# A change to a kernel

A Trainium2 kernel in raw Bass. Each change is traced through the code before it is run; then its result is given, and at the end why.

## The inputs

From the reference program:

~~~python
D_MODEL = 1024
BATCH = 1
SEQ = 256
DEPTH = 2
N_MIXERS = 2
N_LRU = (DEPTH + 1) // 2
N_FOX = DEPTH // 2
D_RNN = D_MODEL
LRU_BLOCKS = 16
LRU_BLOCK_DIM = D_RNN // LRU_BLOCKS
CONV_WIDTH = 4
LRU_C = 8.0
N_HEADS = 16
HEAD_DIM = D_MODEL // N_HEADS
Q_BLOCK = 128
D_FF = 4 * D_MODEL
EPS = 1e-6
NEG_INF = -1e30
DEPTH_2 = 1
SB_WIDTH = D_MODEL // 2
SB_HEAD_DIM = 64
SB_HEADS = SB_WIDTH // SB_HEAD_DIM
SB_BLOCK = 128
HGRN_WIDTH = D_MODEL // 2
HGRN_HEAD_DIM = 128
HGRN_HEADS = HGRN_WIDTH // HGRN_HEAD_DIM
HGRN_CHUNK = 64
N_EXPERTS = 32
TOP_K = 4
D_FF_2 = D_MODEL
SWIGLU_ALPHA = 1.702
SWIGLU_LIMIT = 7.0
EXPERT_BLOCK = 128
DEEPNORM_ALPHA = (2 * DEPTH_2) ** 0.25
DEEPNORM_BETA = (8 * DEPTH_2) ** -0.25
LN_EPS = 1e-5
RMS_EPS = 1e-6
IN_SPLITS = (SB_WIDTH, SB_WIDTH, SB_WIDTH, HGRN_WIDTH, HGRN_WIDTH, HGRN_WIDTH, HGRN_WIDTH, D_MODEL, D_MODEL)
IN_WIDTH = sum(IN_SPLITS)
_drawn_inputs = setup_inputs
def setup_inputs(seed=0):
    out = dict(first_inputs(seed))
    for name, value in second_inputs(seed + 1).items():
        if name != "x":
            out[name + "_2"] = value
    return out
def setup_inputs(seed=0):
    import zlib
    import numpy as np
    out = dict(_drawn_inputs(seed))
    spreads = {}
    factors = {'mix_norm': 3.349,
     'lru_b_r': 3.881,
     'lru_b_i': 2.952,
     'fox_q_gain': 8.0,
     'fox_k_gain': 7.45,
     'hgrn_lb_logits_2': 28.173,
     'hgrn_norm_g_2': 29.556,
     'router_b_2': 16.643,
     'expert_b_up_2': 26.175,
     'expert_b_down_2': 8.0,
     'ln2_b_2': 2.738}
    for name, (base, spread) in spreads.items():
        noise = np.random.default_rng([zlib.crc32(name.encode()), seed]).standard_normal(out[name].shape)
        drawn = base * np.exp(spread * noise) if base else spread * noise
        out[name] = __import__('jax').numpy.asarray(drawn.astype(out[name].dtype))
    for name, factor in factors.items():
        out[name] = (out[name] * factor).astype(out[name].dtype)
    return out
~~~

## The kernel

This version passes the check below. Parts that the changes do not touch are left out, as marked.

~~~python
from contextlib import ExitStack
import concourse.bass as bass
import concourse.mybir as mybir
F32 = mybir.dt.float32
F32R = mybir.dt.float32r
I32 = mybir.dt.int32
U32 = mybir.dt.uint32
ALU = mybir.AluOpType
ACT = mybir.ActivationFunctionType
AX = mybir.AxisListType
P = 128
T = 256
TT = T // P
D = 1024
KD = D // P
NH, HD = 16, 64
SBH, SBW = 8, 512
HGH, HGD, HGW = 4, 128, 512
NE, TOPK = 32, 4
SLOTS = 64
# ... lines 21 to 31 left out
GRIFFIN, MLP, FOX, HYBRID, PANELS = 0, (6, 30), 22, 46, 61
class Steps:
    def __init__(self, sem):
        self.sem, self.n = sem, 0
# ... lines 36 to 40 left out
class Events:
    def __init__(self, nc, ctx):
        sem = lambda name: ctx.enter_context(nc.semaphore(name))
# ... lines 44 to 46 left out
        self.consumed = sem("panels_consumed")
# ... lines 48 to 84 left out
        self.moe_zeroed, self.moe_const = sem("moe_zeroed"), sem("moe_const")
# ... lines 86 to 88 left out
        self.gate_ready, self.gate_T, self.gT_copied = sem("gate_ready"), sem("gate_T"), sem("gate_T_copied")
        self.bias_products = sem("bias_products")
# ... lines 91 to 101 stand in the diff
def flat(t):
    return t.rearrange("p a b -> p (a b)")
class Kernel:
    def __init__(self, nc, ctx, a, out):
        self.nc, self.ctx, self.a, self.out = nc, ctx, a, out
        self.s = Events(nc, ctx)
        sem = lambda name: Steps(ctx.enter_context(nc.semaphore(name)))
        self.dve, self.act, self.pool = sem("dve_step"), sem("act_step"), sem("pool_step")
# ... lines 110 to 115 left out
        self.rows = self.sb("param_rows", [P, P])
        self.ident = self.sb("ident", [P, P])
        self.ones = self.sb("ones", [P, P])
        self.before = self.sb("before", [P, P])
        self.after_ = self.sb("after_", [P, P])
        self.cols = self.sb("param_cols", [P, P])
        self.xn = self.sb("normed", [P, TT, D])
        self.ring_ctx = ExitStack()
        self.ring = self.sb("panel_ring", [P, RING, PANEL], ctx=self.ring_ctx)
    def sb(self, name, shape, dt=F32, ctx=None):
        self.made = self.made + 1
        return (ctx or self.ctx).enter_context(self.nc.sbuf_tensor(f"{name}_{self.made}", shape, dt))
    def ps(self, name, shape, dt=F32):
        return self.ctx.enter_context(self.nc.psum_tensor(name, shape, dt))
# ... lines 130 to 134 left out
    COLS = {"mix": 0, "mlp": 16, "conv_w": 32, "conv_b": 64, "b_r": 72, "b_i": 80, "lam": 88, "lb": 96,
            "q_gain": 104, "k_gain": 105}
    def col(self, name, n, skip=0):
        at = self.COLS[name] + skip
        return self.cols[:, at:at + n]
SMALL_LOADS = 12
def setup_pool(k):
    G, s, pool = k.nc.gpsimd, k.s, k.pool
    G.memset(k.rows[:], 0.0).then_inc(s.const_built, 1)
    G.memset(k.ident[:], 0.0).then_inc(*pool.step())
    G.memset(k.ones[:], 1.0).then_inc(*pool.step())
    G.wait_ge(*pool.last())
    G.affine_select(out=k.ident[:], in_=k.ident[:], compare_op=ALU.not_equal, fill=1.0, base=0,
                    pattern=[[-1, P]], channel_multiplier=1).then_inc(s.const_built, 1)
    G.affine_select(out=k.before[:], in_=k.ones[:], compare_op=ALU.is_gt, fill=0.0, base=0,
                    pattern=[[1, P]], channel_multiplier=-1).then_inc(s.const_built, 1)
    G.affine_select(out=k.after_[:], in_=k.ones[:], compare_op=ALU.is_gt, fill=0.0, base=0,
                    pattern=[[-1, P]], channel_multiplier=1).then_inc(s.const_built, 1)
def setup_act(k):
    A, s, a, rows = k.nc.scalar, k.s, k.a, k.rows
    for tt in range(TT):
        A.dma_start(k.x[:, tt, :], a["x"][0, tt * P:(tt + 1) * P, :]).then_inc(s.x_loaded, 16)
    A.wait_ge(s.const_built, 1)
    A.dma_start(rows[0:16, :], a["mix_norm"].rearrange("l (c p) -> (l c) p", p=P)).then_inc(s.small, 16)
    A.dma_start(rows[16:32, :], a["mlp_norm"].rearrange("l (c p) -> (l c) p", p=P)).then_inc(s.small, 16)
    A.dma_start(rows[32:64, :], a["lru_conv_w"][0].rearrange("l (c p) -> (l c) p", p=P)).then_inc(s.small, 16)
    A.dma_start(rows[64:72, :], a["lru_conv_b"][0].rearrange("(c p) -> c p", p=P)).then_inc(s.small, 16)
    A.dma_start(rows[72:80, :], a["lru_b_r"][0].rearrange("(c n) p -> c (n p)", n=2)).then_inc(s.small, 16)
    A.dma_start(rows[80:88, :], a["lru_b_i"][0].rearrange("(c n) p -> c (n p)", n=2)).then_inc(s.small, 16)
    A.dma_start(rows[88:96, :], a["lru_lambda"][0].rearrange("(c p) -> c p", p=P)).then_inc(s.small, 16)
    A.dma_start(rows[96:104, :], a["hgrn_lb_logits_2"].rearrange("l (c p) -> (l c) p", p=P)).then_inc(s.small, 16)
    for i, name in enumerate(("fox_q_gain", "fox_k_gain")):
        for half in range(2):
            A.dma_start(rows[104 + i:105 + i, half * HD:(half + 1) * HD], a[name]).then_inc(s.small, 16)
def setup_pe(k):
    M, s = k.nc.tensor, k.s
# ... lines 171 to 174 left out
    V, s = k.nc.vector, k.s
# ... lines 176 to 178 left out
def weights_sp(k):
    S, s, a = k.nc.sync, k.s, k.a
    cols = lambda w, j: (w[:, j * 512:(j + 1) * 512].rearrange("(k p) n -> p k n", p=P), KD)
    rows = lambda w, j: (w[j * 512:(j + 1) * 512, :].rearrange("(k p) n -> p k n", p=P), 4)
# ... lines 183 to 205 left out
def rms_act(k, r):
    A, s, st, xn = k.nc.scalar, k.s, k.rms_stats, xn_of(k)
    for g, tiles in enumerate(GROUPS[r]):
        for tt in tiles:
            A.wait_ge(*x_ready(k, r, tt))
            A.activation(xn[:, tt, :], k.x[:, tt, :], ACT.Square, accum_out=st[:, 0, tt:tt + 1]).then_inc(s.squared, 1)
        at = slice(tiles[0], tiles[-1] + 1)
# ... lines 213 to 223 left out
def rms_dve(k, r, gain):
    V, s, dve, st, xn = k.nc.vector, k.s, k.dve, k.rms_stats, xn_of(k)
    for g, tiles in enumerate(GROUPS[r]):
        at = slice(tiles[0], tiles[-1] + 1)
# ... lines 228 to 234 left out
        for tt in tiles:
            V.wait_ge(*x_ready(k, r, tt))
            V.tensor_scalar(xn[:, tt, :], k.x[:, tt, :], st[:, 2, tt:tt + 1], None, ALU.mult).then_inc(s.normed, 1)
        for tt in tiles:
# ... lines 239 to 243 left out
def rms_pe(k, r):
    M, s, xn = k.nc.tensor, k.s, xn_of(k)
    for tt in range(TT):
# ... lines 247 to 255 left out
    M, w, out = k.nc.tensor, k.panel(p, KD), by_four(ps)
# ... lines 257 to 262 left out
    M, w = k.nc.tensor, k.panel(p, KD)
    M.wait_ge(*arrived(k, p))
    for tt in range(TT):
# ... lines 266 to 269 left out
    M, s, w = k.nc.tensor, k.s, k.panel(p, 4)
# ... lines 271 to 274 left out
    for c, tt in steps:
        for half in range(2):
# ... lines 277 to 282 left out
    V, s = k.nc.vector, k.s
    for tt in range(TT):
# ... lines 285 to 291 left out
        sb = lambda n, shape: k.sb(n, shape, ctx=c)
        self.gate = sb("gate", [P, KD, T])
# ... lines 294 to 303 left out
    G, s = k.nc.gpsimd, k.s
# ... lines 305 to 307 left out
    M, s = k.nc.tensor, k.s
# ... lines 309 to 331 left out
    A, s, a, act = k.nc.scalar, k.s, k.a, k.act
# ... lines 333 to 335 left out
        for half in range(2):
# ... lines 337 to 342 left out
    A.activation(u, u, ACT.Exp, scale=-1.0).then_inc(s.lam_exp, 1)
    for j in range(2):
        h4 = slice(4 * j, 4 * j + 4)
        for n, (ps, to, bias) in enumerate(((g.r_ps, g.ra, "b_r"), (g.i_ps, g.ib, "b_i"))):
# ... lines 347 to 360 left out
    V, s, dve = k.nc.vector, k.s, k.dve
# ... lines 362 to 373 left out
    for odd in (13, 11, 9, 7, 5, 3, 1):
# ... lines 375 to 432 left out
class MlpTiles:
    def __init__(self, k, c):
        part = lambda name, n: [k.sb(f"{name}_{p}", [P, n], F32R, ctx=c) for p in ("high", "low")]
# ... lines 436 to 445 left out
def mlp_dve(k, layer, t):
    V, s = k.nc.vector, k.s
# ... lines 448 to 450 left out
    def split(i):
        n = 32 * layer + i
        view, p = mlp_part(k, layer, i)
        to = lambda v: v.rearrange("p (a b) -> p a b", b=view.shape[2])
# ... lines 455 to 462 left out
    def activation(j):
        n = 8 * layer + j
        V.wait_ge(s.a_high, n + 1)
        if j >= 2:
            V.wait_ge(s.part_done, 32 * layer + 8 * (j // 2))
        V.tensor_tensor(t.a[j % 2][1][:], t.sq[j % 2][:], t.a[j % 2][0][:].bitcast(F32), ALU.subtract).then_inc(s.a_low, 1)
# ... lines 469 to 480 left out
    for tt in range(TT):
        V.tensor_copy(k.x[:, tt, :], flat(k.psA[:, 2 * tt:2 * tt + 2, :])).then_inc(s.x_updated, 1)
def mlp_act(k, layer, t):
    A, s = k.nc.scalar, k.s
# ... lines 485 to 487 left out
    def high(i):
# ... lines 489 to 497 left out
        to = t.w[i % 2][0][:].rearrange("p (a b) -> p a b", b=view.shape[2])
        A.activation(to, view, ACT.Copy).then_inc(s.w_high, 1)
    def activation(j):
        n = 8 * layer + j
        A.wait_ge(s.part_done, 32 * layer + 8 * (j // 2) + 2 * (j % 2) + 2)
        if j:
            A.wait_ge(s.u_squared, n)
        A.activation(t.relu[:], flat(k.psB[j % 2][:]), ACT.Relu).then_inc(s.u_read, 1)
        A.wait_ge(s.u_read, n + 1)
        if j >= 2:
            A.wait_ge(s.a_low, n - 1)
        A.activation(t.sq[j % 2][:], t.relu[:], ACT.Square).then_inc(s.u_squared, 1)
        A.wait_ge(s.u_squared, n + 1)
        if j >= 2:
            A.wait_ge(s.part_done, 32 * layer + 8 * (j // 2))
        A.activation(t.a[j % 2][0][:], t.sq[j % 2][:], ACT.Copy).then_inc(s.a_high, 1)
# ... lines 514 to 525 left out
def mlp_pe(k, layer, t):
    M, s = k.nc.tensor, k.s
    M.wait_ge(s.x_updated, 4 * layer + 2)
    for tt in range(TT):
        for half in range(2):
# ... lines 531 to 534 left out
    for i in range(32):
# ... lines 536 to 551 left out
        else:
# ... lines 553 to 555 left out
            at = [v[:].rearrange("p (k t) -> p k t", t=T) for v in t.a[j - 2]]
# ... lines 557 to 567 left out
        sb = lambda n, shape: k.sb(n, shape, ctx=c)
# ... lines 569 to 585 left out
    G, s, pool = k.nc.gpsimd, k.s, k.pool
# ... lines 587 to 592 left out
    G.affine_select(out=f.c_sel[:], in_=f.c_sel[:], compare_op=ALU.not_equal, fill=-1.0, base=0,
                    pattern=[[-1, NH], [0, P]], channel_multiplier=1).then_inc(s.fox_masks, 1)
    for at in (0, 2 * P):
        G.affine_select(out=f.mask[:, at:at + P], in_=f.mask[:, at:at + P], compare_op=ALU.is_ge, fill=NEG, base=0,
                        pattern=[[-1, P]], channel_multiplier=1).then_inc(s.fox_masks, 1)
# ... lines 598 to 600 left out
        for tt in range(TT):
# ... lines 602 to 604 left out
    M = k.nc.tensor
# ... lines 606 to 610 left out
        last = M.matmul(out[:, g, 1, :], pT[:, g, 2 * P:3 * P], vh[:, 1, :], start=False, stop=True)
    return last
def fox_pe(k, f):
    M, s = k.nc.tensor, k.s
# ... lines 615 to 621 left out
        last = M.matmul(k.psA[0:NH, 0, 0:T], f.wf[:, c, :], k.hT[:, c, :], start=(c == 0), stop=(c == KD - 1))
# ... lines 623 to 637 left out
    for g in range(PAIRS + 2):
        if g < PAIRS:
            S = k.psA[:, 2 * (g % 2):2 * (g % 2) + 2, :]
# ... lines 641 to 668 left out
def fox_act(k, f):
    A, s, a, act = k.nc.scalar, k.s, k.a, k.act
# ... lines 671 to 692 left out
    for g in range(PAIRS + 1):
# ... lines 694 to 697 left out
        if g < PAIRS:
            sc = f.score[g % 2]
            A.wait_ge(s.maxed, g + 1)
            for i, h in enumerate((2 * g, 2 * g + 1)):
                for j, cols in enumerate((slice(0, P), slice(P, 3 * P))):
                    last = A.activation(sc[:, i, cols], sc[:, i, cols], ACT.Exp, bias=f.nm[:, h, j:j + 1],
                                        accum_out=f.den[:, h, j:j + 1])
            last.then_inc(s.softmaxed, 1)
def fox_dve(k, f):
    V, s, dve = k.nc.vector, k.s, k.dve
    V.tensor_scalar(f.gain8[:], k.col("q_gain", 1), HD ** -0.5, None, ALU.mult).then_inc(*dve.step())
    for j in range(4):
        part = f.nat[j // 2][:, :, (j % 2) * 512:(j % 2) * 512 + 512]
# ... lines 711 to 736 left out
    for g in range(4):
# ... lines 738 to 741 left out
        else:
            for half in range(2):
                rows = slice(64 * half, 64 * half + 64)
                to = f.kTz[rows, 2 * c0 + half:2 * c0 + 8:2, :]
# ... lines 746 to 748 left out
    for g in range(PAIRS + 2):
        if g >= 2:
# ... lines 751 to 756 left out
            to = f.nat[0][:, :, 2 * q * HD:(2 * q + 2) * HD].rearrange("p t (h d) -> p h t d", d=HD)
            V.tensor_tensor(to, out[:, 0:2], f.den[:, hs, :].unsqueeze(3).to_broadcast([P, 2, 2, HD]),
                            ALU.mult).then_inc(s.values_read, 1)
        if g < PAIRS:
            S, sc, hs = k.psA[:, 2 * (g % 2):2 * (g % 2) + 2, :], f.score[g % 2], slice(2 * g, 2 * g + 2)
# ... lines 762 to 774 left out
        sb = lambda n, shape: k.sb(n, shape, ctx=c)
# ... lines 776 to 797 left out
        sb = lambda n, shape: k.sb(n, shape, ctx=c)
# ... lines 799 to 801 left out
        self.S = sb("hg_scores", [P, HGH * TT, P])
# ... lines 803 to 807 left out
    G, s, pool = k.nc.gpsimd, k.s, k.pool
# ... lines 809 to 815 left out
    G.affine_select(out=h.mask[:, 0:T], in_=h.mask[:, 0:T], compare_op=ALU.is_gt, fill=0.0, base=0,
                    pattern=[[1, T]], channel_multiplier=-1).then_inc(*pool.step())
    G.affine_select(out=h.mask[:, T:], in_=h.mask[:, T:], compare_op=ALU.is_gt, fill=0.0, base=0,
                    pattern=[[1, P]], channel_multiplier=-1).then_inc(*pool.step())
# ... lines 820 to 832 left out
    G, s = k.nc.gpsimd, k.s
# ... lines 834 to 841 left out
    M, s = k.nc.tensor, k.s
# ... lines 843 to 884 left out
        j, tt = n // 2, n % 2
# ... lines 886 to 904 left out
        last = M.matmul(out[:, n, :], kv[:, n, :], qv[:, n, :], start=True, stop=True)
# ... lines 906 to 920 left out
        last = M.matmul(k.psB[1][:, 0, hd * P:(hd + 1) * P], v.K[1][:, hd, 0:P], v.Q[1][:, hd, P:], start=True, stop=True)
# ... lines 922 to 929 left out
        last = M.matmul(k.psB[1][:, 1, cols], v.S[:, 2 * hd + 1, :], h.hv[:, 1, cols], start=False, stop=True)
# ... lines 931 to 947 left out
    A, s, act = k.nc.scalar, k.s, k.act
# ... lines 949 to 1020 left out
def hybrid_dve(k, h, t, v):
    V, s, dve, lb = k.nc.vector, k.s, k.dve, h.lb
# ... lines 1023 to 1055 left out
    def stick_out(g):
        out = k.psA[:, 0, :].rearrange("p (h t d) -> p h t d", t=TT, d=HD)
        V.wait_ge(s.stick_o, g + 1)
        to = h.o_sb[:, :, 256 * g:256 * g + 256].rearrange("p t (h d) -> p h t d", d=HD)
# ... lines 1060 to 1062 left out
    for half in range(2):
        rows = slice(64 * half, 64 * half + 64)
# ... lines 1065 to 1114 left out
    for l in range(LEVELS):
# ... lines 1116 to 1121 left out
        V.copy_predicated(v.S[:], mk, level_out(k.psB[l % 2])).then_inc(s.level_read, 1)
# ... lines 1123 to 1145 left out
    psf = flat(k.psA[:])
    g2 = [h.gates[:, i].rearrange("p t n -> p (t n)") for i in range(2)]
    V.wait_ge(s.consumed, HYBRID + 12)
# ... lines 1149 to 1151 left out
    V.wait_ge(s.consumed, HYBRID + 13)
# ... lines 1153 to 1159 left out
    for tt in range(TT):
        if tt == 0:
            V.wait_ge(s.out_first, 5)
        else:
            V.wait_ge(s.consumed, PANELS)
        V.scalar_tensor_tensor(k.x[:, tt, :], k.x[:, tt, :], ALPHA, flat(k.psA[:, 2 * tt:2 * tt + 2, :]),
                               ALU.mult, ALU.add).then_inc(s.x_updated, 1)
class MoeTiles:
    def __init__(self, k):
        sb = k.sb
        self.ln1 = sb("ln_params", [P, 2, D])
        self.ln = [self.ln1, flat(k.hT[:]).rearrange("p (i n) -> p i n", i=2)]
# ... lines 1172 to 1174 left out
        self.gate = sb("gate_of_token", [P, TT, NE + 1])
        self.brow = sb("b_up", [P, 512])
        self.brow_of = sb("b_up_selector", [P, SLOTS])
        self.same = sb("same_mod_32", [P, NE + 1])
# ... lines 1179 to 1188 stand in the diff
        self.XR, self.XT = k.psB[1][:, 0, :], k.psB[1][:, 1, :]
        self.rw = sb("router_w", [P, KD, NE])
# ... lines 1191 to 1199 left out
        self.st = sb("router_stats", [P, TT, 2])
        self.sel = sb("chosen", [P, TT, NE])
# ... lines 1202 to 1214 stand in the diff
    return k.ring[:, EXPERT_SLOTS[odd][j], :].rearrange("p (k n) -> p k n", k=2 if j < 4 else 4)
LATE_MOE, BIASES = 112 + 64, 16 * (SMALL_LOADS + 5)
def moe_pool(k, m):
    nc, G, s = k.nc, k.nc.gpsimd, k.s
# ... lines 1219 to 1221 left out
    for c in range(4):
        G.wait_ge(s.moe_zeroed, 2 + c)
        G.affine_select(out=m.same[:, 0:NE], in_=m.same[:, 0:NE], compare_op=ALU.not_equal, fill=1.0, base=-NE * c,
                        pattern=[[-1, NE]], channel_multiplier=1).then_inc(s.moe_zeroed, 1)
    G.iota(m.iota[:], pattern=[[1, T]], base=0, channel_multiplier=0, allow_small_or_imprecise_dtypes=True)
# ... lines 1227 to 1241 stand in the diff
                G.wait_ge(*extra_step(s, "pe", e, EXTRAS, EXTRA["pe"]))
                G.sem_inc(s.released, 6)
# ... lines 1244 to 1246 left out
    A, s, w = k.nc.scalar, k.s, m.ln_work[n]
    A.wait_ge(s.ln_var, n + 1)
    A.activation(w[:, 1], w[:, 0], ACT.Sqrt).then_inc(s.ln_root, 1)
def layer_norm_dve(k, m, n, x):
    V, s, dve = k.nc.vector, k.s, k.dve
    bn, mv, w, gain, bias = m.bn[n], m.mv[n], m.ln_work[n], m.ln[n][:, 0, :], m.ln[n][:, 1, :]
    for tt in range(TT):
# ... lines 1254 to 1256 left out
    for tt in range(TT):
# ... lines 1258 to 1264 left out
    for tt in range(TT):
        V.scalar_tensor_tensor(x[:, tt, :], x[:, tt, :], mv[:, tt, 0:1], gain, ALU.subtract, ALU.mult).then_inc(*dve.step())
    V.wait_ge(s.ln_root, n + 1)
    V.wait_ge(s.ln_var, n + 1)
    V.reciprocal(w[:, 1], w[:, 1]).then_inc(*dve.step())
    V.wait_ge(*dve.last())
# ... lines 1271 to 1284 stand in the diff
    sem = {"pe": s.extra_pe, "dve": s.extra_dve, "act": s.extra_act}[engine]
    return sem, (n - steps) + i * steps + e * (EXTRAS * steps)
def extra_passes(E, s, e, tokens, engine, one_pass):
    own = extra_step(s, engine, e, 1, 1)[0]
    with E.If(tokens > SLOTS):
        wait_for_expert(E, s, e)
        E.sem_inc(s.settled, 1)
        with E.Fori(1, EXTRAS + 1) as i:
            with E.If(tokens > i * SLOTS):
                one_pass(i)
                for other in EXTRA:
                    E.wait_ge(*extra_step(s, other, e, i, EXTRA[other]))
                E.sem_inc(s.settled, 1)
            with E.Else():
                E.sem_inc(own, EXTRA[engine])
    with E.Else():
        E.sem_inc(own, EXTRAS * EXTRA[engine])
def moe_pe(k, m):
    nc, M, s = k.nc, k.nc.tensor, k.s
    def gather():
        for tt in range(TT):
            last = halves(m.XR, m.one_hot[:, tt, :], [k.x[:, tt, c:c + 512] for c in (0, 512)],
                          start=(tt == 0), stop=(tt == TT - 1))
        return last
    def transpose_rows():
        for n in range(4):
# ... lines 1311 to 1327 stand in the diff
        return M.matmul(ps[SLOTS:P], lhsT, rhs[1], **flags)
    def up_bias():
        for c in range(4):
            rows, half = slice(NE * c, NE * (c + 1)), slice(SLOTS * (c // 2), SLOTS * (c // 2 + 1))
            M.matmul(m.U[half, c % 2, :], m.brow_of[rows, :], m.brow[rows, :], start=True, stop=False)
    def up_panel(inp, odd, j):
        panel = expert_panel(k, odd, j)
        for r in range(2):
            for q in range(2):
                last = halves(m.U[:, q, :], inp[:, (2 * j + r) % 4, (2 * j + r) // 4, :],
                              [panel[:, r, c:c + 512] for c in (512 * q, D + 512 * q)],
                              start=False, stop=(j == 3 and r == 1))
        return last
    def down_panel(odd, j):
        panel = expert_panel(k, odd, 4 + j)
        for r in range(4):
            c = 4 * j + r
            last = halves(m.DN, m.actT[:, r, j * SLOTS:(j + 1) * SLOTS],
                          [panel[:, r, c0:c0 + 512] for c0 in (0, 512)], start=(c == 0), stop=(c == KD - 1))
        return last
# ... lines 1348 to 1354 stand in the diff
        transpose_pe(k, k.x, 4 * g, 4, k.psB[g], k.ident[:])
    W = k.psA
    M.wait_ge(s.nat_evicted, 12)
    M.wait_ge(s.late, LATE_MOE)
    for tt in range(TT):
# ... lines 1360 to 1363 left out
    M.matmul(W[:, 2, 0:NE], k.before[:], m.sel[:, 0], start=True, stop=True)
    M.matmul(W[:, 3, 0:NE], k.ones[:], m.sel[:, 0], start=True, stop=False)
# ... lines 1366 to 1372 stand in the diff
    M.wait_ge(s.rows_copied, 1)
    transpose_rows().then_inc(s.rows_T, 1)
    M.wait_ge(s.gate_ready, 1)
    for tt in range(TT):
        last = M.transpose(m.S[0:NE, 0, tt * P:(tt + 1) * P], m.gate[:, tt, 0:NE], k.ident[:])
# ... lines 1378 to 1380 left out
    for tt, ps in enumerate((m.S, k.psA[:, 2:4, :])):
        for half in range(2):
            last = M.matmul(ps[:, half, :], m.gT[:, tt * P:(tt + 1) * P], m.bdown[:, half * 512:(half + 1) * 512],
                            start=True, stop=True)
        last.then_inc(s.bias_products, 1)
    M.wait_ge(s.moe_const, 1)
    M.wait_ge(s.counted, 1)
    M.sem_inc(s.settled, 1)
    def expert(e, odd, pair):
        def panel_in(j):
            rounds = pair * 2 + odd if j >= 2 else pair
            M.wait_ge(s.expert_in[EXPERT_SLOTS[odd][j]], rounds * 16 + 16)
        def dense():
            M.wait_ge(s.gather_copied, 1 + e)
            M.wait_ge(s.u_taken, 1 + e)
            M.wait_ge(s.selected, 1 + e)
            up_bias()
            for j in range(3):
# ... lines 1399 to 1425 stand in the diff
            dve_step = lambda n: extra_step(s, "dve", e, i, n)
            act_step = lambda n: extra_step(s, "act", e, i, n)
            M.wait_ge(*dve_step(2))
            gather().then_inc(s.extra_pe, 1)
            M.wait_ge(*act_step(1))
            transpose_rows().then_inc(s.extra_pe, 1)
            M.wait_ge(*dve_step(3))
            M.wait_ge(*act_step(2))
            up_bias()
            up_panel(m.xg_x, odd, 0)
            up_panel(m.xg_x, odd, 1).then_inc(s.extra_pe, 1)
# ... lines 1437 to 1459 stand in the diff
def moe_act(k, m):
    nc, A, s, a = k.nc, k.nc.scalar, k.s, k.a
# ... lines 1462 to 1475 left out
    for tt in range(TT):
# ... lines 1477 to 1483 stand in the diff
    A.wait_ge(s.rows_T, 1)
    A.activation(m.xg[:], m.xT, ACT.Copy).then_inc(s.gather_copied, 1)
    A.wait_ge(s.moe_const, 1)
    A.wait_ge(s.counted, 1)
    A.sem_inc(s.settled, 1)
    with A.Fori(0, NE) as e:
        tokens = nc.values_load(m.cnt[0:1, bass.ds(e, 1)], min_val=0, max_val=T, engines=[A.engine])
        A.wait_ge(s.glu_made, 1 + e)
        A.activation(m.sig, m.glu, ACT.Sigmoid, scale=SWIGLU_ALPHA).then_inc(s.sig_done, 1)
# ... lines 1493 to 1508 stand in the diff
            A.activation(m.xrows[:], m.XR, ACT.Copy).then_inc(s.extra_act, 1)
            A.wait_ge(*pe_step(2))
            A.activation(m.xg_x[:], m.xT, ACT.Copy).then_inc(s.extra_act, 1)
            A.wait_ge(*extra_step(s, "dve", e, i, 4))
            A.activation(m.sig, m.glu, ACT.Sigmoid, scale=SWIGLU_ALPHA).then_inc(s.extra_act, 1)
# ... lines 1514 to 1522 stand in the diff
    nc, V, s, dve = k.nc, k.nc.vector, k.s, k.dve
# ... lines 1524 to 1533 left out
    for tt in range(TT):
        V.max(m.top[:, tt, :], m.logit[:, tt, :]).then_inc(*dve.step())
    V.wait_ge(*dve.last())
    for tt in range(TT):
# ... lines 1538 to 1542 left out
    V.wait_ge(s.moe_const, 1)
    numbers = m.iota[:, 0:NE].unsqueeze(1).to_broadcast([P, TOPK, NE])
    for tt in range(TT):
# ... lines 1546 to 1550 left out
    V.scalar_tensor_tensor(m.slot[:, :, 0:NE], W[:, 2:4, 0:NE], 1.0, m.sel[:], ALU.add, ALU.mult).then_inc(*dve.step())
    V.wait_ge(*dve.last())
# ... lines 1553 to 1559 stand in the diff
        for tt in range(TT):
            if gated:
                yield V.tensor_scalar(out[:, tt, :].rearrange("p (h s) -> p h s", h=2),
                                      ids.unsqueeze(1).to_broadcast([P, 2, SLOTS]), m.slot[:, tt, bass.ds(e, 1)],
                                      m.gate[:, tt, bass.ds(e, 1)], ALU.is_equal, ALU.mult)
            else:
# ... lines 1566 to 1571 stand in the diff
    for one in choose(0, m.iota[:, 0:SLOTS], m.one_hot, False):
        one.then_inc(s.built, 1)
    V.wait_ge(s.moe_zeroed, 6)
    select_bias(0).then_inc(s.selected, 1)
# ... lines 1576 to 1580 left out
    for tt in range(TT):
# ... lines 1582 to 1584 left out
    V.tensor_reduce(m.gate[:, :, 0:NE], m.gated_choice[:].rearrange("p t j e -> p t e j"), axis=AX.X,
                    op=ALU.add).then_inc(s.gate_ready, 1)
    V.wait_ge(s.gate_T, 1)
    V.tensor_copy(m.gT[0:NE, :], m.S[0:NE, 0, 0:T]).then_inc(s.gT_copied, 1)
    V.wait_ge(s.bias_products, 1)
    V.scalar_tensor_tensor(m.acc[:, 0, :], k.x[:, 0, :], ALPHA, flat(m.S[:]), ALU.mult, ALU.add).then_inc(s.u_taken, 1)
    V.wait_ge(s.bias_products, 2)
    V.scalar_tensor_tensor(m.acc[:, 1, :], k.x[:, 1, :], ALPHA, flat(k.psA[:, 2:4, :]), ALU.mult,
                           ALU.add).then_inc(s.summed, 1)
# ... lines 1594 to 1596 left out
    with V.Fori(0, NE) as e:
        tokens = nc.values_load(m.cnt[0:1, bass.ds(e, 1)], min_val=0, max_val=T, engines=[V.engine])
        V.wait_ge(s.selected, 1 + e)
        V.wait_ge(s.built, 2 + e * 2)
        V.wait_ge(s.gated, 1 + e * 2)
        V.wait_ge(s.u_taken, 1 + e)
        V.wait_ge(s.activated, 1 + e)
        V.wait_ge(s.summed, 1 + e * 2)
        V.wait_ge(s.gathered, 1 + e)
        for one in choose(e + 1, m.iota[:, 0:SLOTS], m.one_hot, False):
            one.then_inc(s.built, 1)
        V.wait_ge(s.gated_T, 1 + e)
# ... lines 1609 to 1615 stand in the diff
        V.scalar_tensor_tensor(m.lin, m.lin, 1.0, m.glu, ALU.add, ALU.mult).then_inc(s.lin_made, 1)
        V.wait_ge(s.lin_made, 1 + e)
# ... lines 1618 to 1626 stand in the diff
            ids = m.iota[:, bass.ds(i * SLOTS, SLOTS)]
            for one in choose(e, ids, m.one_hot, False):
                one.then_inc(s.extra_dve, 1)
            V.wait_ge(*pe_step(1))
            select_bias(e).then_inc(s.extra_dve, 1)
            V.wait_ge(*pe_step(4))
            V.tensor_scalar(m.glu, even, SWIGLU_LIMIT, None, ALU.min).then_inc(s.extra_dve, 1)
            V.tensor_scalar(m.lin, odd, -SWIGLU_LIMIT, SWIGLU_LIMIT, ALU.max, ALU.min).then_inc(s.extra_dve, 1)
            V.wait_ge(*own(5))
            V.scalar_tensor_tensor(m.lin, m.lin, 1.0, m.glu, ALU.add, ALU.mult).then_inc(s.extra_dve, 1)
# ... lines 1637 to 1647 stand in the diff
            add_tile(1).then_inc(s.extra_dve, 1)
        extra_passes(V, s, e, tokens, "dve", one_pass)
    for tt in range(TT):
        V.wait_ge(s.scattered, 2 + 2 * NE + tt)
        V.wait_ge(s.summed, 1 + 2 * NE)
        add_tile(tt).then_inc(s.summed, 1)
    V.wait_ge(s.summed, 3 + 2 * NE)
    layer_norm_dve(k, m, 1, m.acc)
def moe_sp(k, m):
    S, s = k.nc.sync, k.s
    w_up, w_down = k.a["expert_w_up_2"][0], k.a["expert_w_down_2"][0]
    def load(e, odd, j):
        at = slice(e, e + 1) if isinstance(e, int) else bass.ds(e, 1)
        if j < 4:
            source = w_up[at, j * 256:(j + 1) * 256, :]
        else:
            source = w_down[at, (j - 4) * 512:(j - 3) * 512, :]
        S.dma_start(expert_panel(k, odd, j), source.rearrange("o (p k) n -> p (o k) n", p=P)).then_inc(
            s.expert_in[EXPERT_SLOTS[odd][j]], 16)
    def slot_free(e, j):
        n = e * 6 + (j - 5 if j >= 2 else j - 11)
        S.wait_ge(s.released, n)
        S.sem_inc(s.settled, 1)
        S.wait_ge(s.consumed, n + PANELS)
    S.wait_ge(s.late, LATE_MOE)
    for j in range(6):
        if j < 3:
            S.wait_ge(s.consumed, PANELS - 3 + j)
        else:
            S.wait_ge(s.x_updated, 10)
        load(0, 0, j)
    for j in range(6):
        if j == 1:
            S.wait_ge(s.consumed, PANELS)
# ... lines 1682 to 1684 left out
    with S.Fori(1, NE // 2) as pair:
        for odd in range(2):
            for j in range(6):
                slot_free(pair * 2 + odd, j)
                S.sem_inc(s.settled, 1)
                load(pair * 2 + odd, odd, j)
    for tt in range(TT):
        S.wait_ge(s.ln_done, 2 + tt + 1)
        S.dma_start(k.out[0, tt * P:(tt + 1) * P, :], m.acc[:, tt, :]).then_inc(s.stored, 16)
    S.wait_ge(s.stored, 16 * TT)
# ... lines 1695 to 1769 left out
~~~

## The check

Each version is built for the chip and then run in the instruction-level simulator with its race detector on. The run must end, and the outputs must be finite and agree with the reference within bounds. A version can fail by a data race, a semaphore race, a deadlock, NaN or inf, wrong values, a read of memory that it has not written, or a refusal by the build. The simulator fills memory that was never written with NaN and refuses most reads of bytes that still belong to an earlier tile.

## Change 1, to the kernel above

~~~diff
--- before.py
+++ after.py
@@ -91,11 +91,11 @@
         self.selected, self.built, self.gated = sem("bias_selected"), sem("one_hot_built"), sem("gated_built")
         self.gathered, self.rows_copied, self.rows_T, self.gather_copied = (
             sem("x_gathered"), sem("rows_copied"), sem("rows_transposed"), sem("gather_copied"))
-        self.up_done, self.u_taken = sem("up_done"), sem("up_read")
+        self.u_taken = sem("up_read")
         self.glu_made, self.sig_done, self.activated = sem("glu_made"), sem("sig_done"), sem("activated")
         self.act_T, self.act_copied = sem("act_T"), sem("act_copied")
-        self.down_done, self.y_copied = sem("down_done"), sem("y_copied")
-        self.gated_T, self.scatter_copied = sem("gated_T"), sem("scatter_copied")
+        self.y_copied, self.y_low = sem("y_high"), sem("y_low")
+        self.gated_T, self.scatter_made, self.gate_summed = sem("gated_T"), sem("scatter_made"), sem("gate_summed")
         self.scattered, self.summed = sem("scattered"), sem("summed")
         self.lin_made = sem("lin_made")
         self.extra_pe, self.extra_dve, self.extra_act = sem("extra_pe"), sem("extra_dve"), sem("extra_act")
@@ -1179,10 +1179,13 @@
         self.iota = sb("iota", [P, T])
         self.one_hot = sb("one_hot", [P, TT, SLOTS])
         self.weighted = sb("gated_one_hot", [P, TT, P])
-        self.scatter = sb("scatter_matrix", [P, T])
+        self.scatter, self.scatter_x = (sb(n, [P, T], F32R) for n in ("scatter_matrix", "extra_scatter_matrix"))
+        self.slot_gate, self.slot_gate_x = (sb(n, [P, 1]) for n in ("gate_of_slot", "extra_gate_of_slot"))
+        self.y, self.y_x = ([sb(n + part, [P, 512], F32R) for part in ("_high", "_low")]
+                            for n in ("expert_out", "extra_expert_out"))
         self.xrows = sb("gathered_rows", [P, 512])
         self.xg = sb("gathered_T", [P, 4, 2, SLOTS])
-        self.glu, self.lin, self.sig, self.y = (flat(k.xn[:])[:, 512 * i:512 * i + 512] for i in range(4))
+        self.glu, self.lin, self.sig, self.unused = (flat(k.xn[:])[:, 512 * i:512 * i + 512] for i in range(4))
         self.actT = sb("activated_T", [P, 4, P])
         self.U, self.AT, self.DN = k.psA[:, 0:2, :], k.psA[:, 2, :], k.psA[:, 3, :]
         self.S = k.psB[0]
@@ -1202,13 +1205,11 @@
         self.choice = sb("choices", [P, TT, TOPK, NE])
         self.gated_choice = sb("gated_choices", [P, TT, TOPK, NE])
         self.xg_x = sb("extra_gathered_T", [P, 4, 2, SLOTS])
-        self.scatter_x = sb("extra_scatter_matrix", [P, T])
-        self.y_x = sb("extra_out", [P, 512])
         self.bn = [sb("bn_stats", [P, TT, 2, 6]) for _ in range(2)]
         self.mv = [sb("mean_var", [P, TT, 2]) for _ in range(2)]
         self.ln_work = [sb("ln_work", [P, 3, TT]) for _ in range(2)]
         self.at4 = self.AT.rearrange("p (n s) -> p n s", s=P)
-        self.at2 = self.AT[:, 0:T]
+        self.GT = self.XR[:, 0:T]
         self.xT = self.XT.rearrange("p (b h s) -> p b h s", b=4, h=2)
 EXPERT_SLOTS = ((1, 2, 3, 4, 5, 6), (7, 0, 3, 4, 5, 6))
 def expert_panel(k, odd, j):
@@ -1227,15 +1228,14 @@
     G.memset(m.slot[:], -1.0)
     G.memset(m.gate[:], 0.0)
     G.memset(m.gT[:], 0.0)
-    G.memset(m.scatter[:], 0.0)
-    G.memset(m.y, 0.0).then_inc(s.moe_const, 1)
+    G.memset(m.unused, 0.0).then_inc(s.moe_const, 1)
     G.wait_ge(s.counted, 1)
     G.sem_inc(s.settled, 1)
     with G.Fori(0, NE) as e:
         tokens = nc.values_load(m.cnt[0:1, bass.ds(e, 1)], min_val=0, max_val=T, engines=[G.engine])
         with G.If(tokens > SLOTS):
             with G.If(tokens < 2 * SLOTS + 1):
-                for step in (3, 4, 6):
+                for step in (3, 4, 7):
                     G.wait_ge(*extra_step(s, "pe", e, 1, step))
                     G.sem_inc(s.released, 2)
             with G.Else():
@@ -1271,14 +1271,14 @@
     newton_rsqrt(V, dve, w[:, 0], w[:, 1], w[:, 2])
     for tt in range(TT):
         V.scalar_tensor_tensor(x[:, tt, :], x[:, tt, :], w[:, 1, tt:tt + 1], bias, ALU.mult, ALU.add).then_inc(s.ln_done, 1)
-EXTRA = {"pe": 9, "dve": 12, "act": 6}
+EXTRA = {"pe": 9, "dve": 14, "act": 6}
 EXTRAS = T // SLOTS - 1
 def wait_for_expert(E, s, e):
-    for event, at, share in ((s.up_done, 2, 1), (s.gathered, 2, 1), (s.scattered, 3, 2), (s.act_T, 2, 1),
-                             (s.down_done, 2, 1), (s.gated_T, 2, 1), (s.gather_copied, 2, 1), (s.act_copied, 2, 1),
-                             (s.y_copied, 2, 1), (s.scatter_copied, 2, 1), (s.built, 4, 2), (s.gated, 3, 2),
-                             (s.rows_copied, 2, 1), (s.rows_T, 2, 1), (s.u_taken, 2, 1), (s.activated, 2, 1),
-                             (s.selected, 2, 1), (s.summed, 3, 2)):
+    for event, at, share in ((s.consumed, PANELS + 6, 6), (s.gathered, 2, 1), (s.scattered, 3, 2), (s.act_T, 2, 1),
+                             (s.gated_T, 2, 1), (s.gather_copied, 2, 1), (s.act_copied, 2, 1), (s.y_copied, 2, 1),
+                             (s.y_low, 2, 1), (s.gate_summed, 2, 1), (s.scatter_made, 2, 1), (s.built, 4, 2),
+                             (s.gated, 3, 2), (s.rows_copied, 2, 1), (s.rows_T, 2, 1), (s.u_taken, 2, 1),
+                             (s.activated, 2, 1), (s.selected, 2, 1), (s.summed, 3, 2)):
         E.wait_ge(event, at + e * share)
 def extra_step(s, engine, e, i, n):
     steps = EXTRA[engine]
@@ -1311,17 +1311,13 @@
             at = 256 * (n // 2) + n % 2
             last = M.transpose(m.XT[:, n * P:(n + 1) * P], m.xrows[:, at:at + 255:2], k.ident[:])
         return last
-    def transpose_activated(frees):
+    def transpose_activated():
         for n in range(4):
             last = M.transpose(m.AT[:, n * P:(n + 1) * P], m.glu[:, n::4], k.ident[:])
-            if n == 0 and frees:
-                last.then_inc(s.consumed, 1)
         return last
-    def transpose_weighted(frees):
+    def transpose_weighted():
         for tt in range(TT):
-            last = M.transpose(m.AT[:, tt * P:(tt + 1) * P], m.weighted[:, tt, :], k.ident[:])
-            if tt == 0 and frees:
-                last.then_inc(s.consumed, 1)
+            last = M.transpose(m.GT[:, tt * P:(tt + 1) * P], m.weighted[:, tt, :], k.ident[:])
         return last
     def halves(ps, lhsT, rhs, **flags):
         M.matmul(ps[0:SLOTS], lhsT, rhs[0], **flags)
@@ -1348,7 +1344,9 @@
     def scatter_tile(tt, matrix, rows):
         for half in range(2):
             r = slice(half * SLOTS, (half + 1) * SLOTS)
-            last = M.matmul(m.S[:, half, :], matrix[r, tt * P:(tt + 1) * P], rows[r], start=True, stop=True)
+            for part in range(2):
+                last = M.matmul(m.S[:, half, :], matrix[r, tt * P:(tt + 1) * P], rows[part][r, :], start=(part == 0),
+                                stop=(part == 1))
         return last
     M.wait_ge(s.ln_done, 2)
     for g in range(2):
@@ -1366,7 +1364,7 @@
     M.matmul(W[:, 3, 0:NE], k.before[:], m.sel[:, 1], start=False, stop=True)
     M.matmul(W[:, 0, 0:NE], k.ones[:], m.sel[:, 0], start=True, stop=False)
     M.matmul(W[:, 0, 0:NE], k.ones[:], m.sel[:, 1], start=False, stop=True).then_inc(s.placed, 1)
-    for event in (s.up_done, s.act_T, s.down_done, s.gated_T, s.scattered):
+    for event in (s.act_T, s.gated_T, s.scattered):
         M.sem_inc(event, 1)
     M.wait_ge(s.built, 2)
     gather().then_inc(s.gathered, 1)
@@ -1399,27 +1397,27 @@
                 panel_in(j)
                 up_panel(m.xg, odd, j).then_inc(s.consumed, 1)
             panel_in(3)
-            up_panel(m.xg, odd, 3).then_inc(s.up_done, 1)
+            up_panel(m.xg, odd, 3).then_inc(s.consumed, 1)
             M.wait_ge(s.built, 4 + e * 2)
-            M.wait_ge(s.rows_copied, 1 + e)
+            M.wait_ge(s.gate_summed, 1 + e)
+            M.wait_ge(s.scatter_made, 1 + e)
             gather().then_inc(s.gathered, 1)
-            M.wait_ge(s.y_copied, 1 + e)
-            M.wait_ge(s.scatter_copied, 1 + e)
+            M.wait_ge(s.y_low, 1 + e)
             M.wait_ge(s.summed, 1 + e * 2)
             scatter_tile(0, m.scatter, m.y).then_inc(s.scattered, 1)
             M.wait_ge(s.activated, 2 + e)
-            transpose_activated(True).then_inc(s.act_T, 1)
+            transpose_activated().then_inc(s.act_T, 1)
             M.wait_ge(s.rows_copied, 2 + e)
             transpose_rows().then_inc(s.rows_T, 1)
+            M.wait_ge(s.gated, 3 + e * 2)
+            transpose_weighted().then_inc(s.gated_T, 1)
             M.wait_ge(s.act_copied, 2 + e)
             panel_in(4)
             down_panel(odd, 0).then_inc(s.consumed, 1)
             M.wait_ge(s.summed, 2 + e * 2)
             scatter_tile(1, m.scatter, m.y).then_inc(s.scattered, 1)
             panel_in(5)
-            down_panel(odd, 1).then_inc(s.down_done, 1)
-            M.wait_ge(s.gated, 3 + e * 2)
-            transpose_weighted(True).then_inc(s.gated_T, 1)
+            down_panel(odd, 1).then_inc(s.consumed, 1)
         tokens = nc.values_load(m.cnt[0:1, bass.ds(e, 1)], min_val=0, max_val=T, engines=[M.engine])
         dense()
         def one_pass(i):
@@ -1437,23 +1435,21 @@
             up_panel(m.xg_x, odd, 2)
             up_panel(m.xg_x, odd, 3).then_inc(s.extra_pe, 1)
             M.wait_ge(*dve_step(7))
-            transpose_activated(False).then_inc(s.extra_pe, 1)
+            transpose_activated().then_inc(s.extra_pe, 1)
+            M.wait_ge(*dve_step(10))
+            transpose_weighted().then_inc(s.extra_pe, 1)
             M.wait_ge(*act_step(4))
             down_panel(odd, 0)
             down_panel(odd, 1).then_inc(s.extra_pe, 1)
-            M.wait_ge(*dve_step(10))
-            M.wait_ge(*act_step(5))
-            transpose_weighted(False).then_inc(s.extra_pe, 1)
-            M.wait_ge(*act_step(6))
+            M.wait_ge(*dve_step(12))
             scatter_tile(0, m.scatter_x, m.y_x).then_inc(s.extra_pe, 1)
-            M.wait_ge(*dve_step(11))
+            M.wait_ge(*dve_step(13))
             scatter_tile(1, m.scatter_x, m.y_x).then_inc(s.extra_pe, 1)
         extra_passes(M, s, e, tokens, "pe", one_pass)
     with M.Fori(0, NE // 2) as pair:
         for odd in range(2):
             expert(pair * 2 + odd, odd, pair)
-    M.wait_ge(s.y_copied, 1 + NE)
-    M.wait_ge(s.scatter_copied, 1 + NE)
+    M.wait_ge(s.y_low, 1 + NE)
     for tt in range(TT):
         M.wait_ge(s.summed, 1 + 2 * NE + tt)
         scatter_tile(tt, m.scatter, m.y).then_inc(s.scattered, 1)
@@ -1477,7 +1473,11 @@
         last = A.activation(m.gts[:, tt, :], m.top[:, tt, 0:TOPK], ACT.Exp, bias=m.st[:, tt, 0:1],
                             accum_out=m.st[:, tt, 1:2])
     last.then_inc(s.top_exp, 1)
-    for event in (s.act_copied, s.y_copied, s.scatter_copied):
+    A.wait_ge(s.moe_const, 1)
+    for to in (m.scatter[:], m.y[0][:], m.y[1][:]):
+        last = A.activation(to, m.unused[:, 0:to.shape[1]], ACT.Copy)
+    last.then_inc(s.y_copied, 1)
+    for event in (s.act_copied, s.gate_summed):
         A.sem_inc(event, 1)
     A.wait_ge(s.gathered, 1)
     A.activation(m.xrows[:], m.XR, ACT.Copy).then_inc(s.rows_copied, 1)
@@ -1493,16 +1493,18 @@
         A.wait_ge(s.gathered, 2 + e)
         A.activation(m.xrows[:], m.XR, ACT.Copy).then_inc(s.rows_copied, 1)
         A.wait_ge(s.act_T, 2 + e)
-        A.wait_ge(s.down_done, 1 + e)
+        A.wait_ge(s.consumed, PANELS + e * 6)
         A.activation(m.actT[:], m.at4, ACT.Copy).then_inc(s.act_copied, 1)
         A.wait_ge(s.rows_T, 2 + e)
-        A.wait_ge(s.up_done, 2 + e)
+        A.wait_ge(s.consumed, PANELS + 4 + e * 6)
         A.activation(m.xg[:], m.xT, ACT.Copy).then_inc(s.gather_copied, 1)
-        A.wait_ge(s.down_done, 2 + e)
+        A.wait_ge(s.gated_T, 2 + e)
+        A.wait_ge(s.y_low, 1 + e)
+        A.activation(m.unused[:, 0:T], m.GT, ACT.Copy, accum_out=m.slot_gate[:]).then_inc(s.gate_summed, 1)
+        A.wait_ge(s.gate_summed, 2 + e)
+        A.wait_ge(s.consumed, PANELS + 6 + e * 6)
         A.wait_ge(s.scattered, 3 + e * 2)
-        A.activation(m.y, m.DN, ACT.Copy).then_inc(s.y_copied, 1)
-        A.wait_ge(s.gated_T, 2 + e)
-        A.activation(m.scatter[:], m.at2, ACT.Copy).then_inc(s.scatter_copied, 1)
+        A.activation(m.y[0][:], m.DN, ACT.Copy, scale=m.slot_gate[:]).then_inc(s.y_copied, 1)
         def one_pass(i):
             pe_step = lambda n: extra_step(s, "pe", e, i, n)
             A.wait_ge(*pe_step(1))
@@ -1514,9 +1516,10 @@
             A.wait_ge(*pe_step(5))
             A.activation(m.actT[:], m.at4, ACT.Copy).then_inc(s.extra_act, 1)
             A.wait_ge(*pe_step(6))
-            A.activation(m.y_x[:], m.DN, ACT.Copy).then_inc(s.extra_act, 1)
+            A.activation(m.unused[:, 0:T], m.GT, ACT.Copy, accum_out=m.slot_gate_x[:]).then_inc(s.extra_act, 1)
+            A.wait_ge(*extra_step(s, "act", e, i, 5))
             A.wait_ge(*pe_step(7))
-            A.activation(m.scatter_x[:], m.at2, ACT.Copy).then_inc(s.extra_act, 1)
+            A.activation(m.y_x[0][:], m.DN, ACT.Copy, scale=m.slot_gate_x[:]).then_inc(s.extra_act, 1)
         extra_passes(A, s, e, tokens, "act", one_pass)
     layer_norm_act(k, m, 1)
 def moe_dve(k, m):
@@ -1553,7 +1556,7 @@
     V.tensor_scalar(m.slot[:, :, 0:NE], m.slot[:, :, 0:NE], -1.0, None, ALU.add).then_inc(*dve.step())
     slots_ready = dve.last()
     V.tensor_copy(m.cnt[:], W[0:1, 0, 0:NE]).then_inc(s.counted, 1)
-    for event in (s.activated, s.gated):
+    for event in (s.activated, s.gated, s.scatter_made, s.y_low):
         V.sem_inc(event, 1)
     V.wait_ge(*slots_ready)
     def choose(e, ids, out, gated):
@@ -1566,6 +1569,10 @@
                 yield V.tensor_scalar(out[:, tt, :], ids, m.slot[:, tt, bass.ds(e, 1)], None, ALU.is_equal)
     def select_bias(e):
         return V.tensor_scalar(m.brow_of[:], k.ones[:, 0:SLOTS], m.same[:, bass.ds(e, 1)], None, ALU.mult)
+    def slots_of_tokens(out):
+        return V.tensor_scalar(out[:], m.GT, 0.0, None, ALU.not_equal)
+    def low_part(y, gate):
+        return V.scalar_tensor_tensor(y[1][:], m.DN, gate[:], y[0][:].bitcast(F32), ALU.mult, ALU.subtract)
     def add_tile(tt):
         return V.tensor_tensor(m.acc[:, tt, :], m.acc[:, tt, :], flat(m.S[:]), ALU.add)
     even, odd = (flat(m.U)[:, i::2] for i in range(2))
@@ -1609,7 +1616,7 @@
         for one in choose(e, m.iota[:, 0:SLOTS], m.weighted, True):
             one.then_inc(s.gated, 1)
         V.wait_ge(s.act_T, 1 + e)
-        V.wait_ge(s.up_done, 2 + e)
+        V.wait_ge(s.consumed, PANELS + 4 + e * 6)
         V.tensor_scalar(m.glu, even, SWIGLU_LIMIT, None, ALU.min).then_inc(s.glu_made, 1)
         V.tensor_scalar(m.lin, odd, -SWIGLU_LIMIT, SWIGLU_LIMIT, ALU.max, ALU.min).then_inc(s.u_taken, 1)
         V.wait_ge(s.u_taken, 2 + e)
@@ -1618,9 +1625,14 @@
         V.wait_ge(s.sig_done, 1 + e)
         V.tensor_tensor(m.glu, m.lin, m.sig, ALU.mult).then_inc(s.activated, 1)
         select_bias(e + 1).then_inc(s.selected, 1)
-        for tt in range(TT):
-            V.wait_ge(s.scattered, 2 + tt + e * 2)
-            add_tile(tt).then_inc(s.summed, 1)
+        V.wait_ge(s.scattered, 2 + e * 2)
+        add_tile(0).then_inc(s.summed, 1)
+        V.wait_ge(s.scattered, 3 + e * 2)
+        add_tile(1).then_inc(s.summed, 1)
+        V.wait_ge(s.gated_T, 2 + e)
+        slots_of_tokens(m.scatter).then_inc(s.scatter_made, 1)
+        V.wait_ge(s.y_copied, 2 + e)
+        low_part(m.y, m.slot_gate).then_inc(s.y_low, 1)
         def one_pass(i):
             own = lambda n: extra_step(s, "dve", e, i, n)
             pe_step = lambda n: extra_step(s, "pe", e, i, n)
@@ -1637,11 +1649,14 @@
             V.wait_ge(*own(6))
             V.wait_ge(*extra_step(s, "act", e, i, 3))
             V.tensor_tensor(m.glu, m.lin, m.sig, ALU.mult).then_inc(s.extra_dve, 1)
-            V.wait_ge(*pe_step(6))
             V.wait_ge(*own(7))
             select_bias(e + 1).then_inc(s.extra_dve, 1)
             for one in choose(e, ids, m.weighted, True):
                 one.then_inc(s.extra_dve, 1)
+            V.wait_ge(*pe_step(6))
+            slots_of_tokens(m.scatter_x).then_inc(s.extra_dve, 1)
+            V.wait_ge(*extra_step(s, "act", e, i, 6))
+            low_part(m.y_x, m.slot_gate_x).then_inc(s.extra_dve, 1)
             V.wait_ge(*pe_step(8))
             add_tile(0).then_inc(s.extra_dve, 1)
             V.wait_ge(*pe_step(9))
~~~

### Trace

1. Hunks in order.
- Events: `up_done`, `down_done` and `scatter_copied` go; `y_low`, `scatter_made` and `gate_summed` come.
- Tiles: `scatter`, `scatter_x`, and a high and low part of `y` and `y_x`, become F32R; `slot_gate` and `slot_gate_x` are new; `unused` takes old `y`'s part of `xn`; `GT` is the first 256 columns of the `XR` bank, replacing `at2` in the `AT` bank.
- Pool: `unused` zeroed; release steps (3, 4, 7).
- `EXTRA["dve"]` 12 to 14; `wait_for_expert` list changed.
- PE: `transpose_weighted` goes to `GT` earlier; `consumed` is counted by panels; `scatter_tile` runs two parts.
- ACT: zero fill, gate sum, scaled `y`.
- DVE: `slots_of_tokens`, `low_part`, both in the dense and extra paths.

2. Does `consumed` still count right? Per expert: j=0..2 give 3, panel 3 gives 4, `down_panel(odd, 0)` gives 5, `down_panel(odd, 1)` gives 6. Expert 0 runs from 61 to 67, expert 31 ends at 253. Waits at `PANELS + 4 + e * 6` mean up finished; `PANELS + 6 + e * 6` mean down finished; `PANELS + e * 6` means the previous down finished. `slot_free(e, 2)` waits for 6e-3+61, the count when expert e-1's panel 2 is done; for j=0 it is 6e-11+61, expert e-2's panel 0. All agree.

3. Do the extra steps count? DVE: one_hot 1, 2; bias 3; glu 4; lin 5; product 6; activated 7; bias 8; weighted 9, 10; scatter 11; low 12; adds 13, 14. PE: gather 1, rows 2, up 3 and 4, activated transpose 5, weighted transpose 6, down 7, scatter 8 and 9. ACT: rows 1, xg 2, sigmoid 3, actT 4, gate 5, y 6. PE waits `dve_step(10)`, `(12)`, `(13)`; ACT waits pe 6 for `GT` and pe 7 for `DN`; DVE waits pe 6 and act 6. Pool's step 7 is the last panel read. All match `{"pe": 9, "dve": 14, "act": 6}`.

4. Who writes the first `scatter` and `y`? ACT copies zeros from `unused` after `moe_const`. PE for e=0 waits `y_low` 1, which is DVE's bare `sem_inc`. Does anything order the fill before `scatter_tile(0, ...)`? PE waited `rows_copied` 1 and `gather_copied` 1, both incremented by later ACT instructions. The Trainium skill (PSUM page) states that ScalarE's queue is strict FIFO, so the fill precedes them. The 512 columns of `unused` are all memset, so the fill reads written bytes.

5. Initial values: PE gives 1 to `act_T`, `gated_T`, `scattered`; ACT gives 1 to `act_copied`, `gate_summed` and, with its last fill, `y_copied`; DVE gives 1 to `activated`, `gated`, `scatter_made`, `y_low`. Every name in `wait_for_expert` at e=0 is then 2, or 3 where it goes up by two, or 4 for `built`. It agrees.

6. Can the loop block? At e=0 PE runs up, then waits `built` 4, which DVE gives after `gathered` 1 and `summed` 1. PE gathers (2), waits `y_low` 1, scatters (2), waits `activated` 2, transposes, waits `rows_copied` 2 (ACT after `gathered` 2), then `gated` 3 (DVE gave it before the activation), then `gated_T` 2. ACT gives `act_copied` 2 needing `act_T` 2 and `consumed` 61. PE runs down 0, waits `summed` 2 (DVE after `scattered` 2), scatters (3), runs down 1 to 67. ACT then writes `y[0]`, DVE `y[1]`, `y_low` 2. PE at e=1 needs `gate_summed` 2 and `scatter_made` 2, both already independent of it. At e=31 the values are 33 for `y_low`, and the tail waits `1 + NE` = 33. No cycle.

7. Reuse of `XR`: the gather of e+1 overwrites `GT`. It waits `gate_summed` 2+e (ACT's read) and `scatter_made` 2+e (DVE's read). `transpose_weighted` overwrites the gathered rows after `rows_copied` 2+e. In the extra path PE waited `act_step(1)`, and a pass ends with waits on both other engines' totals. Closed.

8. Reuse of `DN`: both readers end before `y_low` 2+e, which PE awaits at e+1 before its down products. ACT and DVE reads of `DN` are ordered by `V.wait_ge(s.y_copied, 2 + e)`. Reuse of `y`, `scatter`: ACT and DVE both waited `scattered` 3+2e, after the last scatter read. `slot_gate` is rewritten after ACT's `y_low` 1+e wait; ACT's own read follows `gate_summed` 2+e. Closed.

9. The tail waits `y_low`, not `scatter_made`. Is `scatter` of e=31 complete? `slots_of_tokens` precedes `low_part` on VectorE, whose queue the skill calls strict FIFO; the increment on `low_part` comes after it. Closed on that basis.

10. Two engines read `GT`: `A.activation(m.unused[:, 0:T], m.GT, ...)` and `V.tensor_scalar(out[:], m.GT, 0.0, ...)`. Are they ordered? Dense: ACT starts after `gated_T` 2+e; DVE also waits `scattered` 3+2e, behind `down_panel(odd, 0)`, but no semaphore orders the pair. Extra: ACT and DVE both wait `pe_step(6)`, and nothing orders them. The bytes are only read, so values cannot differ by order, but the Trainium skill's PSUM page says ScalarE read with VectorE read of one bank × quadrant raises a collision. On the chip this is a real hazard, likeliest in an extra pass. Whether the check counts read against read is not shown by the printed lines; a race in the usual sense needs a write. This stays open.

11. Values: `weighted` holds the gate at the token's slot, duplicated over two halves. Transposed, `GT[slot, token]` has at most one nonzero, so the row sum is the gate and `not_equal` gives 0/1. High is F32R of gate·DN and low is gate·DN minus high, so their accumulated sum restores the product. A gate underflowed to 0 contributes 0 either way. Parts accumulate in one bank with `start=(part == 0)`, and the two halves use different banks and row groups, so no group clears another. Correct.

12. Operands: `low_part` has one PSUM tensor, one SBUF tensor and a pointer scalar, within the one-PSUM-input rule. ACT takes a `[P, 1]` scale, which the skill allows. Matmul pairs are both F32R, written by engines as F32R. `.bitcast(F32)` is used as in `mlp_dve`. Space grows by three 2 KiB tiles plus small ones; the total cannot be formed because allocations are left out.

13. Weighing: counts, deadlock freedom, reuse and values close. The riskiest access is the paired `GT` read of step 10, closed only in the sense that both are reads and both are ordered after pe 6 and before the next gather. Second is the 6 KiB of growth. The forecast is a pass, with a bank conflict as the main alternative.

Verdict before the run: it passes the check (chance of passing: 62 in 100).

### Result

The version failed with a data race.

~~~text
PsumBankConflict: PSUM bank conflict (core 0): DVE READ(psB1) and the earlier Activation READ(psB1) both use PSUM bank 6, partitions 0-31, and nothing orders them: the earlier instruction is Activation instruction #290 and engine DVE is only synchronized with Activation instructions through #288.
Prior Instruction I-5656 : ACT Activation wait:S[y_low]>=R[Activation_tmp_5634] out=[dt.float32@normed_10_set+1536:[[2048, 128], [1, 256]], dt.float32@gate_of_slot_104_set:[[1, 128], [1, 1]]] in=[dt.float32@psB1_set:[[1024, 128], [1, 256]], 0, 1, 0] func=ActivationFunctionType.Copy  update:S[gate_summed]++1
Current Instruction I-6647 : DVE TensorScalarPtr wait:S[gated_T]>=R[DVE_tmp_6630] out=[dt.float32r@scatter_matrix_102_set:[[256, 128], [1, 256]]] in=[dt.float32@psB1_set:[[1024, 128], [1, 256]], 0] op0=AluOpType.not_equal reverse0=False op1=AluOpType.bypass reverse1=False apply_transpose=False is_tensor_scalar_addr=False is_scalar_tensor_tensor=False is_tensor_tensor_scan=False negate_second_output=False  update:S[scatter_made]++1
~~~

## Trying a fix

Step 10 found this: Activation #290 (I-5656, `update:S[gate_summed]`) and DVE I-6647 (`update:S[scatter_made]`) are its dense pair on `GT`, bank 6 of psB1; DVE is synchronized only through #288. A repair must put DVE's read behind ACT's, also in `one_pass`.

~~~diff
--- before.py
+++ after.py
@@ -1631,4 +1631,5 @@
         add_tile(1).then_inc(s.summed, 1)
         V.wait_ge(s.gated_T, 2 + e)
+        V.wait_ge(s.gate_summed, 2 + e)
         slots_of_tokens(m.scatter).then_inc(s.scatter_made, 1)
         V.wait_ge(s.y_copied, 2 + e)
@@ -1655,4 +1656,5 @@
                 one.then_inc(s.extra_dve, 1)
             V.wait_ge(*pe_step(6))
+            V.wait_ge(*extra_step(s, "act", e, i, 5))
             slots_of_tokens(m.scatter_x).then_inc(s.extra_dve, 1)
             V.wait_ge(*extra_step(s, "act", e, i, 6))
~~~

`gate_summed` 2+e and ACT's extra step 5 arrive when ACT's read of `GT` is complete, so DVE reads after it. No count changes. ACT's gate sum needs only `gated_T` and the previous `y_low`, or PE step 6, none of which waits on this DVE instruction, so no cycle appears. The other shared bank, `DN`, is already ordered. What remains is a fault later in the run, in an extra pass or in the values, that the early stop hid. Chance of passing: 84 in 100.

The patched version passed the check.

The run confirms that the two waits together remove the conflict; it tests neither hunk alone, and the patched version was not run on a chip. The patch cures the fault and gives up only the overlap of the two `GT` reads. The forecast's "needs only `gated_T` and the previous `y_low`" is false: ScalarE also waits earlier, as in `A.wait_ge(s.consumed, PANELS + 4 + e * 6)`. None of those waits needs this VectorE read, so no cycle follows. The forecast's "must put DVE's read behind ACT's" is too strong: an order with ScalarE's read behind VectorE's would also keep the two reads apart.

## Why change 1 failed

The deciding rule is on the Trainium skill's PSUM page: two engines may not use one bank and quadrant unordered, reads against reads included. Before the change no such pair existed: ScalarE alone read the transposed weights, through `m.at2` in the `AT` bank, and ScalarE alone read `m.DN`. On a chip the harm comes when the reads overlap: the page reports an error for the run, and mostly wrong data for the colliding readers.

The trace in hindsight. Step 10 reached the exact pair, named the missing order in both paths and cited the skill page, then set it aside with "a race in the usual sense needs a write". That definition was assumed. The printed check names only "a data race"; the result files the PSUM bank conflict under that name, and the cited page includes reads against reads, so the two `GT` lines were reason enough to forecast a failure. Step 13 then called the access closed "in the sense that both are reads", against step 10's own "This stays open".

Step 5 is wrong on one name: at e=0 `wait_for_expert` wants `consumed` at `PANELS + 6`, which is 67, not 2, 3 or 4. Steps 4 and 9 read completion order out of "strict FIFO", which the page states of the queue; the patched version keeps those orders, and the simulator pass settles nothing there for a chip. The 6 KiB of growth feared in step 13 is also in the patched version, which built.

To carry over. When a change gives a PSUM bank and quadrant a second reader on another engine, look for an order between the two reads, by one semaphore or by a chain of waits; a shared wait on the producer orders neither against the other, and a read against a read of one bank and quadrant counts as a conflict.
